# A change to a kernel

A Trainium2 kernel in raw Bass. Each change is traced through the code before it is run; then its result is given, and at the end why.

## The inputs

From the reference program:

~~~python
D_MODEL = 1024
BATCH = 1
SEQ = 512
DEPTH = 1
DEC_BATCH = 8
DEC_SEQ = 1
PAST_LEN = 2048
PAGE_SIZE = 128
PLE_DIM = 256
D_FF = 2816
EPS = 1e-6
H_GLA = 4
DK_GLA = 64
DV_GLA = 128
GLA_RANK = 16
GLA_GATE_TEMP = 16.0
GLA_CHUNK = 64
H_NSA = 8
G_NSA = 2
R_NSA = H_NSA // G_NSA
D_NSA = 64
CMP_LEN = 32
CMP_STRIDE = 16
CMP_HIDDEN = 128
SEL_BLOCK = 64
N_SELECT = 16
WINDOW = 512
Q_BLOCK = 128
FORCE_SCORE = 1e4
NEG_INF = -1e30
ATTN_SCALE = D_NSA ** -0.5
ROPE_THETA = 500000.0
ROPE_DIM = D_NSA // 4
MIX_WIDTH = H_GLA * DV_GLA + H_NSA * D_NSA
IN_SPLITS = (H_GLA * DK_GLA, H_GLA * DK_GLA, H_GLA * DV_GLA, H_GLA * DV_GLA, GLA_RANK,
             H_NSA * D_NSA, 6 * G_NSA * D_NSA, 3 * H_NSA)
IN_COLS = sum(IN_SPLITS)
kernel_name = 'hymba_gla_nsa_macaron_decoder_step'
~~~

The reference program's inputs, by name, type and shape:

~~~text
x_prompt: float32 [1, 512, 1024]
x_sample: float32 [8, 1, 1024]
cache_nsa: float32 [1, 160, 128, 4, 2, 64]
state_win: float32 [1, 8, 512, 2, 2, 64]
state_gla: float32 [1, 8, 4, 64, 128]
page_table: int32 [8, 16]
p_prompt: float32 [1, 1, 512, 256]
p_sample: float32 [1, 8, 1, 256]
ffn1_norm_pre: float32 [1, 1024]
ffn1_norm_post: float32 [1, 1024]
ffn1_w_in: float32 [1, 1024, 5632]
ffn1_w_out: float32 [1, 2816, 1024]
mix_norm_pre: float32 [1, 1024]
mix_norm_post: float32 [1, 1024]
w_mix_in: float32 [1, 1024, 2856]
w_gla_a2: float32 [1, 16, 256]
b_gla_a: float32 [1, 256]
gla_out_norm: float32 [1, 128]
cmp_pos_k: float32 [1, 32, 64]
w_cmp_k1: float32 [1, 2048, 128]
w_cmp_k2: float32 [1, 128, 64]
cmp_pos_v: float32 [1, 32, 64]
w_cmp_v1: float32 [1, 2048, 128]
w_cmp_v2: float32 [1, 128, 64]
w_mix_out: float32 [1, 1024, 1024]
ffn2_norm_pre: float32 [1, 1024]
ffn2_norm_post: float32 [1, 1024]
ffn2_w_in: float32 [1, 1024, 5632]
ffn2_w_out: float32 [1, 2816, 1024]
ple_norm_pre: float32 [1, 1024]
ple_w_gate: float32 [1, 1024, 1024]
ple_w_proj: float32 [1, 256, 1024]
ple_norm_post: float32 [1, 1024]
~~~

## The kernel

This version passes the check below. Parts that the changes do not touch are left out, as marked.

~~~python
from contextlib import ExitStack
import numpy as np
import concourse.bass as bass
from concourse import mybir
F32 = mybir.dt.float32
I32 = mybir.dt.int32
ACT = mybir.ActivationFunctionType
ALU = mybir.AluOpType
AX_X = mybir.AxisListType.X
P = 128
D_MODEL, D_FF, PLE_DIM = 1024, 2816, 256
SEQ, NB = 512, 8
T = SEQ + NB
HT = T // 2
KC = D_MODEL // P
FC = D_FF // P
GW = 256
EPS = 1e-6
H_GLA, DK, DV, RANK = 4, 64, 128, 16
H_NSA, G, R, D = 8, 2, 4, 64
PAST, PAGE = 2048, 128
NPG = PAST // PAGE
CMP_LEN, STRIDE, HIDDEN = 32, 16, 128
SELB, N_SEL, WINDOW = 64, 16, 512
NCP = (SEQ - CMP_LEN) // STRIDE + 1
NCS = (PAST + 1 - CMP_LEN) // STRIDE + 1
# ... lines 27 to 33 left out
QG, KG, VG, RG, QN, KCM, VCM, KSL, VSL, KWN, VWN = 0, 2, 4, 8, 12, 16, 17, 18, 19, 20, 21
NT = SEQ // P
# ... lines 36 to 72 left out
def build(nc, ins, outs, consts):
    ctx = ExitStack()
    with ctx:
        def sb(name, cols, dt=F32, parts=P):
            return ctx.enter_context(nc.sbuf_tensor(name, [parts, cols], dt))
        def sem(name):
            return ctx.enter_context(nc.semaphore(name))
        banks = ctx.enter_context(nc.psum_tensor("banks", [P, 8, 512], F32))
        ARENA = 53080
        arena = sb("arena", ARENA)
# ... lines 83 to 89 left out
        def at(o, *dims):
            n = int(np.prod(dims))
            v = arena[:, o:o + n]
            if len(dims) == 1:
                return v
            names = "abcde"[:len(dims)]
            return v.rearrange(f"p ({' '.join(names)}) -> p {' '.join(names)}",
                               **{k: d for k, d in zip(names, dims)})
# ... lines 98 to 102 left out
        hid = at(o_hid, FC, T)
        win = at(o_win, 4, KC, GW)
        wout = at(o_wout, 2, FC, GW)
        ident = at(cut(P), P)
# ... lines 107 to 122 left out
        vcm = at(cut((NB + 1) * P), NB + 1, P)
# ... lines 124 to 128 left out
        kvs = at(cut(6 * P), 6, P)[0:NB]
# ... lines 130 to 156 left out
        o_b = o_wout
# ... lines 158 to 171 left out
        pts = at(o_hid + KCM * T, 16, 64)
# ... lines 173 to 175 left out
        pct, pcgt = at(o_m + 256, 64), at(o_m + 320, 64)
# ... lines 177 to 266 left out
        def sp_mixer_small(sp):
            sp.dma_start(wa2[0:RANK], ins["w_gla_a2"][0]).then_inc(small_loaded, 16)
            sp.dma_start(overlap[0:NCS], consts["overlap"]).then_inc(small_loaded, 16)
# ... lines 270 to 347 left out
        def pool_mixer_prep(pool):
# ... lines 349 to 353 left out
            for q in range(6):
                if q >= 2:
                    pool.wait_ge(roped, q - 1)
                pool.tensor_tensor(sq2[:, q % 2], hid[:, ROPE[q]], rope_c, ALU.mult).then_inc(cos_made, 1)
        def act_mixer_prep(act, link):
            act.wait_ge(proj_ready, 23)
            act.activation(halves(ag[0:56]), pair(4)[0:56], ACT.Copy).then_inc(proj_kept_a, 1)
# ... lines 361 to 369 left out
        def dve_mixer_prep(dve, link):
            dve.wait_ge(rope_loaded, 80)
            for q in range(6):
# ... lines 373 to 378 left out
                dve.tensor_tensor(rope_out(q), v, sq2[:, q % 2], ALU.add).then_inc(roped, 1)
            for hp in range(2):
                dve.wait_ge(z_ready, hp + 1)
                dve.tensor_scalar(halves(la[:, hp]), pair(4 + 2 * hp), cols[:, COL_BA + hp:COL_BA + hp + 1], None,
                                  ALU.add).then_inc(z_read, 1)
# ... lines 384 to 408 left out
        def pe_turn(pe):
# ... lines 410 to 418 left out
            for i in range(NT):
                pe.transpose(banks[:, 7, 24 * i:24 * i + 24], ag[32:56, i * P:(i + 1) * P], ident[32:56, 32:56])
            pe.transpose(banks[0:NB, 7, 96:120], ag[32:56, SEQ:T], ident[32:56, 32:56]).then_inc(turned, 1)
# ... lines 422 to 433 left out
        def pe_hidden(pe, bank, kind, n):
            src = xv if kind else xk
            for m in range(16):
                rhs = src.rearrange("p g (n s) -> p g n s", s=8)[:, :, m // 8:m // 8 + n, m % 8]
                mm = pe.matmul(banks[:, bank, 0:2 * n].rearrange("p (g n) -> p g n", g=G), w1[:, kind, m, :], rhs,
                               start=(m == 0), stop=(m == 15))
            mm.then_inc(ring_filled, 1)
        def pe_second(pe, bank, kind, n):
            for g in range(G):
                h = hk[:, kind, g * n:(g + 1) * n]
                if kind == 0:
                    mm = pe.matmul(banks[D * g:D * g + D, bank, 0:n], w2[:, 0, :], h, start=True, stop=True)
                else:
                    mm = pe.matmul(banks[0:n, bank, g * D:g * D + D], h, w2[:, 1, :], start=True, stop=True)
            mm.then_inc(ring_filled, 1)
        def pe_position(pe):
# ... lines 450 to 452 left out
            for kind, o in ((0, COL_PK), (1, COL_PV)):
                for m in range(16):
                    mm = pe.matmul(banks[:, 4, kind:kind + 1], w1[:, kind, m, :], cols[:, o + m:o + m + 1],
                                   start=(m == 0), stop=(m == 15))
            mm.then_inc(ckv_ready, 1)
        def pe_sample(pe, b, first=False, last_b=False):
            for qd in range(4):
                pe.wait_ge(kvr_made, 4 * b + qd + 1)
                for kind in range(3):
                    u = 3 * qd + kind
                    free(pe, b, u, first)
                    for tile in range(2):
                        for x in range(2):
# ... lines 466 to 468 left out
                            tr = pe.transpose(banks[:, u % 4, c:c + P], src, ident)
                    tr.then_inc(ring_filled, 1)
# ... lines 471 to 483 left out
            pe_hidden(pe, 0, 0, NCS)
            pe_hidden(pe, 2, 1, NCS)
            scores(range(2, 4)).then_inc(sel_scored, 1)
            pe.wait_ge(ring_a, 8 * b + 7)
            pe_second(pe, 1, 0, NCS)
            pe.wait_ge(ring_a, 8 * b + 8)
            pe_second(pe, 3, 1, NCS)
        def pe_cache(pe):
# ... lines 492 to 495 left out
            for kind, src in ((0, KCM), (1, VCM)):
                free(pe, NB, kind, False)
                for g in range(G):
                    for t in range(2):
                        mm = pe.matmul(banks[D * t:D * t + D, kind, g * 256:(g + 1) * 256], ident[:, D * g:D * g + D],
                                       hid[:, src, 0:SEQ].rearrange("p (n t) -> p n t", t=2)[:, :, t],
                                       start=True, stop=True)
                mm.then_inc(ring_filled, 1)
# ... lines 504 to 511 left out
        def read_turn(copy, b, u):
            kind, qd = u % 3, u // 3
            if kind < 2:
                return copy((xv if kind else xk)[:, :, qd * 256:(qd + 1) * 256],
                            banks[:, u % 4, :].rearrange("p (g c) -> p g c", g=G)).then_inc(ring_v if u % 2 else ring_a, 1)
# ... lines 517 to 521 left out
        def act_cache(act, link):
            act.wait_ge(ckv_ready, 1)
            link(act.activation(ckv, banks[:, 4, 0:2], ACT.Copy))
            act.sem_inc(ckv_made, 1)
            def copy(o, i):
                return act.activation(o, i, ACT.Copy)
            with act.Fori(0, NB) as b:
# ... lines 529 to 531 left out
                for kind in range(2):
                    act.wait_ge(ring_filled, 16 * b + 13 + kind)
                    act_gelu(act, 2 * kind, kind, NCS)
            act.wait_ge(ring_filled, 16 * NB + 1)
            copy(xk[:, :, 0:256], banks[:, 0, :].rearrange("p (g c) -> p g c", g=G)).then_inc(ring_a, 1)
# ... lines 537 to 539 left out
        def dve_cache(dve, link):
# ... lines 541 to 543 left out
            def sample(b, first=False):
# ... lines 545 to 551 left out
                copy(kct[:, bass.ds(b, 1)].rearrange("p o c -> p (o c)"), banks[:, 1, 0:NCS]).then_inc(ring_v, 1)
                dve.wait_ge(ring_filled, 16 * b + 16)
                copy(vcm[0:NCS, bass.ds(b, 1)].rearrange("p o c -> p (o c)"), banks[0:NCS, 3, 0:P]).then_inc(ring_v, 1)
# ... lines 555 to 558 left out
            copy(xv[:, :, 0:256], banks[:, 1, :].rearrange("p (g c) -> p g c", g=G)).then_inc(ring_v, 1)
# ... lines 560 to 562 left out
            copy(vcm[0:NCP, NB], banks[0:NCP, 1, 0:P]).then_inc(ring_v, 1)
# ... lines 564 to 575 left out
        def pe_window(pe):
            for b in range(NB + 1):
                if b < NB:
# ... lines 579 to 584 left out
                    for w in range(NT):
                        tr = pe.transpose(banks[:, b % 2, w * P:(w + 1) * P], kwin[:, b % 2, w], ident)
                    tr.then_inc(kwin_turned, 1)
                if b >= 1:
# ... lines 589 to 596 left out
                    mm = pe.matmul(banks[0:64, 2, :], q, kwts[:, (b - 1) % 2], start=(b == 1), stop=(b == NB))
                    mm.then_inc(win_scored, 1)
            for col, key in ((0, KWN), (1, KSL)):
                for b in range(NB):
                    pe.matmul(banks[0:64, 3, col:col + 1], at(o_qbrot, 9, 64)[:, b], hid[:, key, SEQ + b:SEQ + b + 1],
                              start=(b == 0), stop=(b == NB - 1))
            for b in range(NB):
                mm = pe.matmul(banks[0:64, 3, 8:8 + NCS], at(o_qbraw, 9, 64)[:, b], kct[:, b], start=(b == 0), stop=(b == NB - 1))
            mm.then_inc(rest_scored, 1)
        def act_window(act, link):
            act.wait_ge(sel_scored, NB)
            act.wait_ge(kvr_made, 4 * NB)
            for k in range(4):
                act.activation(ssel[:, k * 512:(k + 1) * 512], banks[0:64, 4 + k, :], ACT.Copy).then_inc(sel_kept, 1)
            act.activation(ea.rearrange("p b h -> p h b"), la[:, :, SEQ:T], ACT.Exp, scale=1.0 / 16.0).then_inc(ea_made, 1)
            for b in range(NB):
# ... lines 613 to 615 left out
                act.activation(kwts[:, b % 2], banks[:, b % 2, :], ACT.Copy).then_inc(kwt_made, 1)
# ... lines 617 to 620 left out
        gla_stored, rows_stored, st_stored = sem("gla_stored"), sem("rows_stored"), sem("st_stored")
# ... lines 622 to 624 left out
        ptw = at(o_m, NT, 64)
        pn = at(o_m + 484, 2, NB)[0:64]
        pnt = at(o_qbraw, 2, 64)[0:NB]
        o_dec = o_win + 5120
        dec = at(o_dec, 3, 2, NT)
# ... lines 630 to 649 left out
        def dve_maxima(dve, link):
# ... lines 651 to 653 left out
            link(dve.tensor_reduce(st[:, 0:1], banks[0:64, 3, 8:8 + NCS], X, ALU.max))
# ... lines 655 to 670 left out
        def dve_select(dve, link):
# ... lines 672 to 675 left out
            link(dve.tensor_tensor(imp, imp, forced[0:64, 1], ALU.add))
# ... lines 677 to 682 left out
            link(dve.tensor_tensor(cmps[:, 0], cmps[:, 0], cmps[:, 1], ALU.add))
            link(dve.tensor_reduce(rank, cmps[:, 0], X, ALU.add))
# ... lines 685 to 689 left out
            for t in range(2):
                link(dve.tensor_tensor(sv[:, :, t], sv[:, :, t], mask, ALU.add))
# ... lines 692 to 700 left out
        def act_exps(act):
            act.wait_ge(cmp_max, 1)
            act.activation(pcs, banks[0:64, 3, 8:8 + NCS], ACT.Exp, bias=st[:, 1:2], scale=SCALE,
# ... lines 704 to 706 left out
        def act_keep_cmp(act):
            act.wait_ge(cmp_turned, 1)
            act.activation(at(o_m + 256, P)[0:NCS], banks[0:NCS, 0, 0:P], ACT.Copy).then_inc(pct_made, 1)
# ... lines 710 to 712 left out
        def act_keep_probs(act):
            for k, (o, i) in enumerate((
                    (pts[:, 0:8].rearrange("p a c -> p (a c)"), banks[:, 1, :]),
                    (pts[:, 8:16].rearrange("p a c -> p (a c)"), banks[:, 4, :]),
                    (ptw.rearrange("p a c -> p (a c)"), banks[:, 5, 0:256]),
                    (pnt.rearrange("p a c -> p (a c)"), banks[0:NB, 5, 256:256 + P]))):
                act.wait_ge(p_turned, min(k, 2) + 1)
                act.activation(o, i, ACT.Copy).then_inc(pt_made, 1)
        def pe_turn_cmp(pe):
            pe.wait_ge(cmp_probs, 1)
            pe.transpose(banks[0:NCS, 0, 0:64], pcs, ident[0:64, 0:64])
            pe.transpose(banks[0:NCS, 0, 64:128], pcg, ident[0:64, 0:64]).then_inc(cmp_turned, 1)
        def pe_importance(pe):
            pe.wait_ge(pct_made, 1)
            pe.matmul(banks[0:64, 1, 0:NSB], pct[0:NCS], overlap[0:NCS], start=True, stop=True).then_inc(imp1_ready, 1)
            pe.wait_ge(imp1_kept, 1)
            pe.matmul(banks[0:64, 1, 0:NSB], group_sum[0:64], imp1, start=True, stop=True).then_inc(imp_ready, 1)
        def pe_turn_sample_probs(pe):
            pe.wait_ge(sel_probs, 1)
            pe.wait_ge(win_probs, 1)
            for j in range(16):
                tr = pe.transpose(banks[:, 4 if j // 8 else 1, j % 8 * 64:(j % 8 + 1) * 64], ssel[:, j * P:(j + 1) * P],
                                  ident[0:64, 0:64])
                if j % 8 == 7:
                    tr.then_inc(p_turned, 1)
            for w in range(NT):
                pe.transpose(banks[:, 5, w * 64:(w + 1) * 64], sw[:, w * P:(w + 1) * P], ident[0:64, 0:64])
            for k in range(2):
                tr = pe.transpose(banks[0:NB, 5, 256 + k * 64:256 + (k + 1) * 64], pn[:, k], ident[0:64, 0:64])
            tr.then_inc(p_turned, 1)
# ... lines 743 to 748 left out
        def dve_decay(dve, link):
            for hp in range(2):
                for c in range(NT):
                    x = slice(c * P, (c + 1) * P)
                    dve.tensor_tensor_scan(gb[:, hp, x], la[:, hp, x], la[:, hp, x], 0.0, ALU.add, ALU.bypass).then_inc(dscan, 1)
            dve.wait_ge(dscan, 8)
            for hp in range(2):
                for c in range(NT):
                    x = slice(c * P, (c + 1) * P)
                    dve.tensor_scalar(e1[:, hp, x], gb[:, hp, x], gb[:, hp, c * P + 63:c * P + 64], None,
                                      ALU.subtract).then_inc(b_ready, 1)
        def dve_decayed(dve, link):
            dve.wait_ge(e_ready, 1)
            link(dve.tensor_copy(dec[:, 2], e1.rearrange("p h (c t) -> p h c t", c=NT)[:, :, :, P - 1]))
            dve.scalar_tensor_tensor(out=e1, in0=hid[:, QG:QG + 2, 0:SEQ], scalar=DK ** -0.5, in1=e1,
                                     op0=ALU.mult, op1=ALU.mult).then_inc(qk_ready, 1)
            dve.tensor_tensor(e2, hid[:, KG:KG + 2, 0:SEQ], e2, ALU.mult).then_inc(qk_ready, 1)
        def dve_sample_states(dve, link):
            for b in range(NB):
# ... lines 768 to 770 left out
                for h in range(H_GLA):
                    hp, x = h // 2, slice(DK * (h % 2), DK * (h % 2) + DK)
                    dve.scalar_tensor_tensor(out=sst[x, b, hp], in0=banks[x, 4 + b % 2, h * DV:(h + 1) * DV],
                                             scalar=hid[x, KG + hp, SEQ + b:SEQ + b + 1], in1=sst[x, b, hp],
                                             op0=ALU.mult, op1=ALU.add).then_inc(vb_used, 1)
                if b == 3:
                    dve_decayed(dve, link)
        def dve_gla_chunk(dve, link, c):
# ... lines 779 to 786 left out
            for hp in range(2):
# ... lines 788 to 790 left out
                else:
                    link(dve.tensor_scalar(gs[:, hp], gs[:, hp], dec[:, 1, hp, c:c + 1], None, ALU.mult))
                    link(dve.scalar_tensor_tensor(out=gs[:, hp], in0=kv, scalar=dec[:, 2, hp, c:c + 1], in1=gs[:, hp],
                                                  op0=ALU.mult, op1=ALU.add))
            dve.sem_inc(kv_used, 1)
            if c < NT - 1:
# ... lines 797 to 803 left out
        def dve_gla_norm(dve, link, h):
# ... lines 805 to 807 left out
            link(dve.scalar_tensor_tensor(out=hid[:, VG + h], in0=hid[:, VG + h], scalar=cols[:, COL_GO:COL_GO + 1],
                                          in1=v, op0=ALU.mult, op1=ALU.mult))
            dve.wait_ge(gsilu, h + 1)
            dve.tensor_tensor(hid[:, RG + h], hid[:, RG + h], hid[:, VG + h], ALU.mult).then_inc(mix_g, 1)
        def act_decay(act, link):
            T16 = 1.0 / 16.0
            act.wait_ge(b_ready, 8)
            g4 = gb.rearrange("p h (c t) -> p h c t", c=NT)
# ... lines 816 to 819 left out
        def act_keep_keys(act):
            for k in range(2):
                act.wait_ge(kf_turned, k + 1)
                act.activation(kft[:, 2 * k:2 * k + 2].rearrange("p c h d -> p (c h d)"), banks[:, k, :], ACT.Copy).then_inc(kf_made, 1)
        def act_gla_chunk(act, c):
            for hh in range(2):
                act.wait_ge(o_ready, 2 * c + hh + 1)
                act.activation(hid[:, VG + hh:VG + hh + 3:2, c * P:(c + 1) * P],
                               banks[:, 6 + hh, 0:256].rearrange("p (c t) -> p c t", c=2), ACT.Copy).then_inc(o_kept, 1)
        def act_sample_out(act):
            act.wait_ge(os_ready, 1)
            for hh in range(2):
                act.activation(hid[:, VG + hh:VG + hh + 3:2, SEQ:T],
                               banks[:, 3, 0:4 * NB].rearrange("p (c b h) -> p c b h", c=2, h=2)[:, :, :, hh], ACT.Copy,
                               scale=DK ** -0.5).then_inc(os_kept, 1)
        def act_gate(act):
            act.wait_ge(proj_kept_v, 6)
            act.wait_ge(proj_kept_a, 6)
            for h in range(H_GLA):
                act.activation(hid[:, RG + h], hid[:, RG + h], ACT.Silu).then_inc(gsilu, 1)
        def act_gla_norm(act):
            act.wait_ge(os_kept, 2)
            act.wait_ge(o_kept, 8)
            for h in range(2):
                act.activation(sq2[:, h], hid[:, VG + h], ACT.Square).then_inc(gsq, 1)
            for h in range(H_GLA):
                act.wait_ge(gstat, h + 1)
                if h < 2:
                    act.activation(sq2[:, h], hid[:, VG + h + 2], ACT.Square).then_inc(gsq, 1)
                act.activation(halves(head_root[h]), pair(2 if h % 2 else 6), ACT.Sqrt, bias=eps_col,
                               scale=float(D_MODEL // DV)).then_inc(groot, 1)
        def pe_gla_keys(pe):
            pe.wait_ge(qk_ready, 2)
            for k in range(2):
                for c in range(2):
                    for hp in range(2):
                        x = (2 * k + c) * P
                        tr = pe.transpose(banks[:, k, (2 * c + hp) * P:(2 * c + hp + 1) * P], e2[:, hp, x:x + P], ident)
                tr.then_inc(kf_turned, 1)
        def pe_gla_scores(pe, c):
            x = slice(c * P, (c + 1) * P)
# ... lines 861 to 864 left out
            for hh in range(2):
                r_ = slice(DK * hh, DK * hh + DK)
                for hp in range(2):
                    mm = pe.matmul(banks[:, 4 + hh, hp * P:(hp + 1) * P], e2[r_, hp, x], e1[r_, hp, x], start=True, stop=True)
                mm.then_inc(a_ready, 1)
# ... lines 870 to 874 left out
            for hh in range(2):
                for hp in range(2):
                    h = 2 * hp + hh
                    mm = pe.matmul(banks[DK * hh:DK * hh + DK, 2, hp * P:(hp + 1) * P],
                                   kft[:, c, hp, DK * hh:DK * hh + DK], vtok[:, c, h * DV:(h + 1) * DV],
                                   start=True, stop=True)
            mm.then_inc(kv_ready, 1)
        def pe_gla_out(pe, c):
            x = slice(c * P, (c + 1) * P)
# ... lines 884 to 888 left out
            for hh in range(2):
                pe.wait_ge(att_made, 2 * c + hh + 1)
                r_ = slice(DK * hh, DK * hh + DK)
                for hp in range(2):
                    h = 2 * hp + hh
                    o = banks[:, 6 + hh, hp * P:(hp + 1) * P]
                    mm = pe.matmul(o, vtok[:, c, h * DV:(h + 1) * DV], att[:, h], start=True, stop=(c == 0))
                    if c > 0:
                        mm = pe.matmul(o, gsd[r_, hp], e1[r_, hp, x], start=False, stop=True)
                mm.then_inc(o_ready, 1)
        def pe_sample_gla(pe):
            pe.wait_ge(qg_made, 2)
            for hp in range(2):
                for b in range(NB):
                    o = 2 * (hp * NB + b)
                    mm = pe.matmul(banks[:, 3, o:o + 2], sst[:, b, hp], qg_pair[:, hp, b], start=True, stop=True)
            mm.then_inc(os_ready, 1)
        def pe_gla_norm(pe):
            pe.wait_ge(o_kept, 8)
            pe.wait_ge(os_kept, 2)
            pe.wait_ge(kv_used, NT)
            for h in range(H_GLA):
# ... lines 911 to 913 left out
                for a in range(2):
                    mm = pe.matmul(banks[:, (2 if h % 2 else 6) + a, 0:HT], ones, sq2[:, h % 2, a * HT:(a + 1) * HT], start=True, stop=True)
                mm.then_inc(gstat, 1)
# ... lines 917 to 951 left out
        def tile_units(i):
            return [("c", i, 0)] + [(kind, i, r) for r in range(R) for kind in ("s", "w")]
# ... lines 954 to 957 left out
        SAMPLE_AT = tuple(range(5, 5 + 4 * NB, 4))
        before = lambda u, kinds: sum(x[0] in kinds for x in UNITS[:u])
        place = lambda i: TILES.index(i) % 2
# ... lines 961 to 966 left out
        amx8, acf8 = small[:, 50:58], at(o_b + 10801, 8)
        def pe_scores(pe, u):
            kind, i, r = UNITS[u]
            q = slice(i * P, (i + 1) * P)
# ... lines 971 to 975 left out
            for g in range(G):
                rows_ = slice(D * g, D * g + D)
                b = 2 * (u % 2) + g
                if kind == "c":
                    for r in range(R):
                        mm = pe.matmul(banks[:, b, r * NCP:(r + 1) * NCP], hid[rows_, QN + r, q], kct[rows_, NB, 0:NCP],
                                       start=True, stop=True)
                else:
                    which = 0 if kind == "s" else 1
                    key = keys_g1[:, which] if g else hid[:, (KSL, KWN)[which]]
                    mm = pe.matmul(banks[:, b, 0:(i + 1) * P], qr[:, r, q], key[:, 0:(i + 1) * P], start=True, stop=True)
            mm.then_inc(s_scored, 1)
        def pe_turn_probs(pe, u):
            kind, i, r = UNITS[u]
            pe.wait_ge(p_scaled, 2 * (u + 1))
            if u:
# ... lines 992 to 998 stand in the diff
                else:
                    for j in range(i + 1):
                        tr = pe.transpose(banks[:, 4 + g, j * P:(j + 1) * P], pr[:, u % 2, g, j * P:(j + 1) * P], ident)
            tr.then_inc(t_done, 1)
        def pe_values(pe, u):
            kind, i, r = UNITS[u]
# ... lines 1005 to 1007 left out
            if kind == "s" and r == 0 and TILES.index(i) >= 2:
                pe.wait_ge(ao_kept, TILES.index(i) - 1)
            for g in range(G):
                o = banks[D * g:D * g + D, 6 + place(i), r * P:(r + 1) * P]
                if kind == "s":
                    pe.matmul(o, vcm[0:NCP, NB, D * g:D * g + D], ptc[place(i)][0:NCP, g, r * P:(r + 1) * P],
                              start=True, stop=False, skip_group_check=True)
                for j in range(i + 1):
                    mm = pe.matmul(o, kvtok[:, j, 3 if kind == "s" else 5, D * g:D * g + D],
                                   prt[:, u % 2, g, j * P:(j + 1) * P], start=False, stop=(kind == "w" and j == i),
                                   skip_group_check=True)
            mm.then_inc(pv_done, 1)
        def pe_attention(pe):
# ... lines 1021 to 1025 left out
            for u in range(len(UNITS)):
                if u + 2 < len(UNITS):
                    pe_scores(pe, u + 2)
                pe_turn_probs(pe, u)
                if u:
                    pe_values(pe, u - 1)
                if u in SAMPLE_AT:
# ... lines 1033 to 1038 stand in the diff
                kind, i, r = UNITS[u]
                b = 2 * (u % 2)
                dve.wait_ge(s_scored, u + 1)
                if kind == "c":
                    c, n = cp[place(i)], before(u, "c")
                    if n >= 2:
                        dve.wait_ge(t_done, UNITS.index(("c", TILES[n - 2], 0)) + 1)
                    add = cmp_add[:, i].unsqueeze(1).broadcast_to([P, R, NCP])
                    for g in range(G):
                        dve.tensor_tensor(c[:, g], banks[:, b + g, 0:R * NCP].rearrange("p (r n) -> p r n", r=R), add,
                                          ALU.add).then_inc(c_read, 1)
# ... lines 1050 to 1052 left out
                    dve.tensor_tensor(c8, c8, amx8.unsqueeze(2).broadcast_to([P, G * R, NCP]), ALU.subtract).then_inc(c_sub, 1)
                else:
                    d = banks[:, b:b + 2, i * P:(i + 1) * P]
                    link(dve.tensor_tensor(d, d, causal_add.unsqueeze(1).broadcast_to([P, 2, P]), ALU.add))
                    m = slice(2 * (u % 2), 2 * (u % 2) + 2)
                    link(dve.tensor_reduce(amx[:, m], banks[:, b:b + 2, 0:(i + 1) * P], AX_X, ALU.max))
                    dve.tensor_scalar(anm[:, m], amx[:, m], -SCALE, None, ALU.mult).then_inc(m_made, 1)
            def scales(u):
                kind, i, r = UNITS[u]
                if kind == "c":
                    dve.wait_ge(c_exp, before(u, "c") + 1)
                    c8 = cp[place(i)].rearrange("p g r n -> p (g r) n")
                    link(dve.tensor_reduce(acf8, c8, AX_X, ALU.add))
                    link(dve.reciprocal(acf8, acf8))
                    link(dve.tensor_tensor(acf8, acf8, gates[:, i, 0:24:3], ALU.mult))
                    link(dve.tensor_tensor(c8, c8, cmp_ok[:, i].unsqueeze(1).broadcast_to([P, G * R, NCP]), ALU.mult))
                    dve.tensor_tensor(c8, c8, acf8.unsqueeze(2).broadcast_to([P, G * R, NCP]), ALU.mult).then_inc(p_scaled, 2)
                else:
# ... lines 1071 to 1075 left out
                    for g in range(G):
# ... lines 1077 to 1080 left out
            for u in range(len(UNITS)):
                scales(u)
                if u in NORM_AT:
                    dve_gla_norm(dve, link, NORM_AT.index(u))
                if u + 2 < len(UNITS):
                    maxima(u + 2)
        def act_attention(act):
            def exps(u):
# ... lines 1089 to 1097 left out
                for g in range(G):
# ... lines 1099 to 1101 left out
            def keep_turned_probs(u):
                kind, i, r = UNITS[u]
                if kind == "c":
# ... lines 1105 to 1107 left out
                    act.activation(ptc[place(i)][0:NCP], banks[0:NCP, 4:6, :], ACT.Copy).then_inc(pt_kept, 1)
                else:
                    users = [v for v in range(u) if v % 2 == u % 2 and UNITS[v][0] != "c"]
                    if users:
                        act.wait_ge(pv_done, before(users[-1], "sw") + 1)
                    act.activation(prt[:, u % 2, :, 0:(i + 1) * P], banks[:, 4:6, 0:(i + 1) * P], ACT.Copy).then_inc(pt_kept, 1)
            def keep_out(i):
                act.wait_ge(pv_done, before(last_of(i), "sw") + 1)
                act.activation(hid[:, QN:QN + R, i * P:(i + 1) * P],
# ... lines 1117 to 1125 stand in the diff
                act.wait_ge(t_done, u + 1)
                keep_turned_probs(u)
                for i in TILES:
                    if last_of(i) == u - 2:
                        keep_out(i)
                if u + 2 < len(UNITS):
                    exps(u + 2)
                if u in SAMPLE_AT:
                    keep_sample(SAMPLE_AT.index(u))
            for i in TILES:
                if last_of(i) >= len(UNITS) - 2:
                    keep_out(i)
# ... lines 1138 to 1143 stand in the diff
            eng.wait_ge(o_ready, 2 * NT)
            eng.wait_ge(o_kept, 2 * NT)
            eng.wait_ge(gla_stored, 32)
            def sample(b):
                for pg in range(NPG):
                    n = eng.value_load(ptab[0:1, bass.ds(b * NPG + pg, 1)], min_val=0, max_val=cache.shape[0] - 1)
                    eng.dma_start(vbuf[s][64 * (pg % 2):64 * (pg % 2) + 64, pg // 2],
                                  cache[bass.ds(n, 1), :, :, 3 * P:4 * P].rearrange("o p t c -> p (o t) c")).then_inc(v_loaded[s], 16)
                eng.dma_start(vwbuf[s], ins["state_win"][0, bass.ds(b, 1)].rearrange("o (w p) v g d -> p (o w) v (g d)", p=P)[:, :, 1])\
                    .then_inc(v_loaded[s], 16)
            sample(s)
            with eng.Fori(1, NB // 2) as i:
                eng.wait_ge(so_used, 2 * i + s - 1)
# ... lines 1157 to 1176 stand in the diff
        yo_turned, yo_a, yo_v, y_stored = sem("yo_turned"), sem("yo_a"), sem("yo_v"), sem("y_stored")
        o_kv = o_kvtok
        pstage = at(o_kv, 5, PLE_DIM)
        pT = at(o_kv + 5 * PLE_DIM, 2, T)
        wp = at(o_wout, 2, D_MODEL)
        yo = at(o_n, 2, D_MODEL)
        def pool_stores(pool):
# ... lines 1184 to 1189 left out
            pool.dma_start(outs["nsa_rows_sample"].rearrange("l b s k g d -> (l b s) (k g d)"),
                           kvs[:, 0:4].rearrange("p k c -> p (k c)")).then_inc(rows_stored, 16)
            ws = outs["win_sample"].rearrange("l b s k g d -> (l b) s (k g d)")
            pool.dma_start(ws[:, WINDOW - 1, :], kvs[:, 4:6].rearrange("p k c -> p (k c)")).then_inc(rows_stored, 16)
# ... lines 1194 to 1201 left out
            for hh in range(2):
                x = slice(DK * hh, DK * hh + DK)
                pool.tensor_copy(qg_pair[x, :, :, hh], hid[x, QG:QG + 2, SEQ:T]).then_inc(qg_made, 1)
# ... lines 1205 to 1212 left out
            for w, chunk in enumerate((KSL, KWN)):
                for made in (lambda: pool.memset(keys_g1[0:D, w], 0.0),
                             lambda: pool.tensor_copy(keys_g1[D:P, w], hid[D:P, chunk, 0:SEQ]),
                             lambda: pool.memset(hid[D:P, chunk, 0:SEQ], 0.0)):
# ... lines 1217 to 1220 left out
            for hh in range(2):
                pool.dma_start(outs["gla_sample"][0].rearrange("b (c h) d e -> h d (b c) e", h=2)[hh],
                               sst[DK * hh:DK * hh + DK].rearrange("p b c e -> p (b c) e")).then_inc(st_stored, 16)
# ... lines 1224 to 1230 left out
            pool.wait_ge(st_stored, 32)
# ... lines 1232 to 1235 left out
        def sp_out_weights(sp, groups):
            wo = ins["w_mix_out"][0]
            for q in groups:
                sp.wait_ge(rest_scored, 1) if q < 2 else sp.wait_ge(pv_done, 2 * R * NT)
                c = slice(q * GW, (q + 1) * GW)
                sp.dma_start(win[:, q, 0:4], wo[0:512, c].rearrange("(k p) n -> p k n", p=P)).then_inc(win_loaded[q], 16)
                for g in range(G):
                    sp.dma_start(win[D * g:D * g + D, q, 4:8],
# ... lines 1244 to 1250 stand in the diff
            sp.wait_ge(st_stored, 32)
            sp_ffn_out(sp, 1, ins["ffn2_w_out"][0], first=True)
            sp_ffn_in(sp, 1, ins["ffn2_w_in"][0], lambda e: e.wait_ge(y_ready, 16))
            sp_ffn_out(sp, 1, ins["ffn2_w_out"][0], first=False)
            wg = ins["ple_w_gate"][0].rearrange("(k p) n -> p k n", p=P)
            for q in range(4):
# ... lines 1257 to 1261 left out
            for i in range(NT + 1):
                sp.wait_ge(yo_a, i + 1)
                sp.wait_ge(yo_v, i + 1)
                if i < NT:
                    sp.dma_start(yp[:, i], yo[:, i % 2]).then_inc(y_stored, 16)
                else:
                    sp.dma_start(outs["y_sample"].rearrange("b s d -> (b s) d"), yo[0:NB, i % 2]).then_inc(y_stored, 16)
# ... lines 1269 to 1275 stand in the diff
                    pe.wait_ge(win_loaded[m // 2], win_base["out"][m // 2] + 48)
                if m >= 4:
                    pe.wait_ge(y_kept, Y0["out"] + m - 3)
                pe_chunk(pe, 2 * (m % 4), lambda k: win[:, m // 2, k, m % 2 * P:(m % 2 + 1) * P], hid[:, RG:RG + KC], KC)\
                    .then_inc(y_ready, 1)
            pe.wait_ge(y_kept, Y0["out"] + KC)
            pe_post_stats(pe, 1)
            pe.wait_ge(p_loaded, 32)
            for c in range(2):
                for i in range(NT):
                    tr = pe.transpose(banks[:, 2 + c, i * P:(i + 1) * P], pstage[:, i, c * P:(c + 1) * P], ident)
            for c in range(2):
                tr = pe.transpose(banks[:, 4, c * NB:(c + 1) * NB], pstage[0:NB, 4, c * P:(c + 1) * P], ident[0:NB, 0:NB])
            tr.then_inc(p_turned2, 1)
            pe.wait_ge(p_kept, 1)
        def act_embedding(act):
            act.wait_ge(p_turned2, 1)
            act.activation(pT[:, :, 0:SEQ], banks[:, 2:4, :], ACT.Copy)
            act.activation(pT[:, :, SEQ:T], banks[:, 4, 0:2 * NB].rearrange("p (c t) -> p c t", c=2), ACT.Copy).then_inc(p_kept, 1)
# ... lines 1295 to 1307 left out
        def act_ple(act):
            def square(m):
                act.wait_ge(ple_y, m + 1)
                act.wait_ge(ysq_used, Y0["ple"] + m - 1)
                act.activation(sq2[:, m % 2], hid[:, m], ACT.Square).then_inc(y_kept, 1)
# ... lines 1313 to 1320 left out
        def dve_ple(dve):
            y0 = Y0["ple"]
            def total(m):
# ... lines 1324 to 1327 left out
                else:
                    dve.tensor_tensor(ssum, ssum, sq2[:, m % 2], ALU.add).then_inc(ysq_used, 1)
            for m in range(KC):
                dve.wait_ge(u_ready, 44 + m + 1)
                dve.wait_ge(sig_made, m + 1)
                dve.tensor_tensor(halves(hid[:, m]), halves(gtmp2 if m % 2 else gtmp), pair(4 * (m % 2) + 2), ALU.mult).then_inc(ple_y, 1)
# ... lines 1334 to 1338 left out
        def pe_outputs(pe):
            pe.wait_ge(h_ready, 5 * KC)
            pe.wait_ge(rs_read, 8)
            for i in range(NT + 1):
                m = P if i < NT else NB
# ... lines 1344 to 1346 left out
                for c in range(KC):
                    tr = pe.transpose(banks[0:m, 2 * (i % 2) + c // 4, c % 4 * P:(c % 4 + 1) * P], hT[:, c, i * P:i * P + m], ident)
                tr.then_inc(yo_turned, 1)
        def keep_outputs(eng, copy, sem_, half):
            for i in range(NT + 1):
                m = P if i < NT else NB
# ... lines 1353 to 1357 left out
        def _(sp):
# ... lines 1359 to 1361 left out
            sp.dma_start(ident, consts["ident"]).then_inc(x_loaded, 16)
# ... lines 1363 to 1376 left out
            for j in range(PROJ_G):
# ... lines 1378 to 1381 left out
                if j in (6, 7):
                    for rr in range(2):
                        for g in range(G):
                            c0 = C_QN + g * R * D + (2 * (j - 6) + rr) * D
                            sp.dma_start(win[:, j % 4, :, rr * P + g * D:rr * P + (g + 1) * D],
                                         wm[:, :, c0:c0 + D]).then_inc(win_loaded[j % 4], 16)
# ... lines 1388 to 1417 left out
        def pe_ffn(pe, n):
# ... lines 1419 to 1438 left out
            for m in range(KC):
# ... lines 1440 to 1443 left out
                pe_chunk(pe, 2 * (m % 4), lambda k: wout[:, m // 2 % 2, k, m % 2 * P:(m % 2 + 1) * P], hid, FC)\
                    .then_inc(y_ready, 1)
        @block.tensor
        def _(pe):
            xs = at(o_wout, 5, D_MODEL)
            pe.wait_ge(x_loaded, 48)
            for c in range(KC):
                pe.transpose(banks[:, 7, c * NB:(c + 1) * NB], xs[0:NB, 4, c * P:(c + 1) * P], ident[0:NB, 0:NB])
            for c in range(KC):
                if c >= 4:
                    pe.wait_ge(h_ready, c - 3)
                for i in range(NT):
                    last = pe.transpose(banks[:, c % 4, i * P:(i + 1) * P], xs[:, i, c * P:(c + 1) * P], ident)
                last.then_inc(x_turned, 1)
            pe.wait_ge(rows_loaded, 12 * 16)
            pe.transpose(banks[:, 6, 0:NCOL], at(o_n, P)[0:NCOL], ident[0:NCOL, 0:NCOL]).then_inc(cols_turned, 1)
# ... lines 1460 to 1516 left out
        def act_keep_y(act, phase):
            y0 = Y0[phase]
            for m in range(KC):
                act.wait_ge(y_ready, y0 + m + 1)
                act.activation(halves(nT[:, m]), pair(2 * (m % 4)), ACT.Copy)
# ... lines 1522 to 1525 left out
        def _(act):
# ... lines 1527 to 1538 left out
            for m in range(0, 2 * PROJ_G, 2):
                act.wait_ge(proj_ready, m + 1)
                act.activation(halves(hid[:, m]), pair(2 * (m % 4)), ACT.Copy).then_inc(proj_kept_a, 1)
            act_mixer_prep(act, link)
            keep_turned(act, lambda o, i: act.activation(o, i, ACT.Copy), kept_a, 0)
# ... lines 1544 to 1560 left out
            keep_outputs(act, lambda o, i: act.activation(o, i, ACT.Copy), yo_a, 0)
# ... lines 1562 to 1576 left out
        def dve_sum_squares(dve, phase, k):
            y0 = Y0[phase]
            for m in range(KC):
# ... lines 1580 to 1582 left out
                else:
                    dve.wait_ge(ysq_used, y0 + m)
                    last = dve.tensor_tensor(ssum, ssum, sq2[:, m % 2], ALU.add).then_inc(ysq_used, 1)
            dve.wait_ge(ysq_used, y0 + KC)
            dve.sem_inc(ssum_ready, 1)
        def dve_post_norm(dve, link, k, gi, y=None):
            dve_rs(dve, link, k)
            y = nT if y is None else y
            for c in range(KC):
                link(dve.scalar_tensor_tensor(out=y[:, c], in0=y[:, c], scalar=gains[:, gi, c:c + 1], in1=rs,
                                              op0=ALU.mult, op1=ALU.mult))
                dve.tensor_tensor(hT[:, c], hT[:, c], y[:, c], ALU.add).then_inc(h_ready, 1)
        def dve_ffn(dve, n):
            def chunk(k, kk, c):
                dve.wait_ge(u_ready, k + 1)
                dve.wait_ge(silu_ready, k + 1)
                dve.tensor_tensor(hid[:, kk], gtmp, pair(4 * c + 2), ALU.mult).then_inc(hid_ready, 1)
# ... lines 1600 to 1607 left out
        def _(dve):
# ... lines 1609 to 1612 left out
            link(dve.tensor_copy(hT[:, :, SEQ:T], banks[:, 7, 0:KC * NB].rearrange("p (c t) -> p c t", c=KC)))
            for c in range(KC):
                dve.wait_ge(x_turned, c + 1)
                dve.tensor_copy(hT[:, c, 0:SEQ], banks[:, c % 4, :]).then_inc(h_ready, 1)
# ... lines 1617 to 1627 left out
            for m in range(1, 2 * PROJ_G, 2):
                dve.wait_ge(proj_ready, m + 1)
                dve.tensor_copy(halves(hid[:, m]), pair(2 * (m % 4))).then_inc(proj_kept_v, 1)
            dve_mixer_prep(dve, link)
            keep_turned(dve, dve.tensor_copy, kept_v, 1)
            dve_cache(dve, link)
            dve_decay(dve, link)
# ... lines 1635 to 1640 stand in the diff
            dve_pre_norm(dve, link, 4, 4)
            dve_ffn(dve, 1)
            dve_sum_squares(dve, "ffn2", 2)
            dve_post_norm(dve, link, 5, 5)
            dve.wait_ge(h_ready, 4 * KC)
            dve_pre_norm(dve, link, 6, 6)
            dve_ple(dve)
            dve_post_norm(dve, link, 7, 7, hid)
# ... lines 1649 to 1653 left out
OUTS = [("y_prompt", (1, SEQ, D_MODEL)), ("y_sample", (NB, 1, D_MODEL)),
        ("nsa_rows_prompt", (1, 1, SEQ, 4, G, D)), ("win_prompt", (1, 1, WINDOW, 2, G, D)),
        ("gla_prompt", (1, 1, H_GLA, DK, DV)), ("nsa_rows_sample", (1, NB, 1, 4, G, D)),
        ("win_sample", (1, NB, WINDOW, 2, G, D)), ("gla_sample", (1, NB, H_GLA, DK, DV))]
# ... lines 1658 to 1674 left out
~~~

## The check

Each version is built for the chip and then run in the instruction-level simulator with its race detector on. The run must end, and the outputs must be finite and agree with the reference within bounds. A version can fail by a data race, a semaphore race, a deadlock, NaN or inf, wrong values, a read of memory that it has not written, or a refusal by the build. The simulator fills memory that was never written with NaN and refuses most reads of bytes that still belong to an earlier tile.

## Change 1, to the kernel above

~~~diff
--- before.py
+++ after.py
@@ -992,7 +992,7 @@
                 pe.wait_ge(pt_kept, u)
             for g in range(G):
                 if g == 1 and u - 1 in SAMPLE_AT:
-                    pe.wait_ge(so_kept, G * (SAMPLE_AT.index(u - 1) + 1))
+                    pe.wait_ge(so_kept, SAMPLE_AT.index(u - 1) + 1)
                 if kind == "c":
                     for r in range(R):
                         tr = pe.transpose(banks[0:NCP, 4 + g, r * P:(r + 1) * P], cp[place(i)][:, g, r], ident)
@@ -1033,6 +1033,7 @@
                     pe.wait_ge(pt_kept, u + 1)
                     pe_sample_values(pe, SAMPLE_AT.index(u))
             pe_values(pe, len(UNITS) - 1)
+            pe_sample_turn(pe)
         def dve_attention(dve, link):
             dve.wait_ge(late_loaded, 48)
             def maxima(u):
@@ -1117,9 +1118,9 @@
                                banks[:, 6 + place(i), :].rearrange("p (r t) -> p r t", r=R), ACT.Copy).then_inc(ao_kept, 1)
             def keep_sample(b):
                 act.wait_ge(so_used, b + 1)
-                for g in range(G):
-                    x = slice(D * g, D * g + D)
-                    act.activation(hid[x, QN:QN + R, SEQ + b], banks[x, 5, R * g:R * g + R], ACT.Copy).then_inc(so_kept, 1)
+                if b == 0:
+                    act.wait_ge(st_stored, 32)
+                act.activation(so_tok[:, b], banks[0:H_NSA, 5, 0:P], ACT.Copy).then_inc(so_kept, 1)
             exps(0)
             exps(1)
             for u in range(len(UNITS)):
@@ -1138,6 +1139,7 @@
         vbuf = [at(o_b + 2560 * s, 8, 2, P) for s in range(2)]
         vwbuf = [at(o_b + 2560 * s + 2048, NT, P) for s in range(2)]
         v_loaded = [sem("v_loaded0"), sem("v_loaded1")]
+        so_ready, mix_s = sem("so_ready"), sem("mix_s")
         so_used, so_kept, vload_begun = sem("so_used"), sem("so_kept"), sem("vload_begun")
         def load_values(eng, s):
             cache = ins["cache_nsa"][0].rearrange("n (p t) k g d -> n p t (k g d)", t=2)
@@ -1157,20 +1159,32 @@
                 if s:
                     eng.sem_inc(vload_begun, 1)
                 sample(2 * i + s)
+        so_tok = at(o_b + 6640, NB, P)[0:H_NSA]
         def pe_sample_values(pe, b):
             s = b % 2
-            o, x = banks[:, 5, 0:H_NSA], slice(H_NSA * b, H_NSA * b + H_NSA)
-            def add(w, v, **flags):
-                return pe.matmul(o, w, v, **{"start": False, "stop": False, **flags})
-            add(kvs[:, 3], pnt[:, 0, x], start=True)
-            add(kvs[:, 5], pnt[:, 1, x])
-            add(vcm[0:NCS, b], pcgt[0:NCS, x])
+            o, x = banks[0:H_NSA, 5, 0:P], slice(H_NSA * b, H_NSA * b + H_NSA)
+            def add(p, v, **flags):
+                return pe.matmul(o, p, v, **{"start": False, "stop": False, **flags})
+            add(pnt[:, 0, x], kvs[:, 3], start=True)
+            add(pnt[:, 1, x], kvs[:, 5])
+            add(pcgt[0:NCS, x], vcm[0:NCS, b])
             pe.wait_ge(v_loaded[s], 16 * (NPG + 1) * (b // 2 + 1))
             for j in range(16):
-                add(vbuf[s][:, j // 2, j % 2], pts[:, j, x])
+                add(pts[:, j, x], vbuf[s][:, j // 2, j % 2])
             for w in range(NT):
-                mm = add(vwbuf[s][:, w], ptw[:, w, x], stop=(w == NT - 1))
+                mm = add(ptw[:, w, x], vwbuf[s][:, w], stop=(w == NT - 1))
             mm.then_inc(so_used, 1)
+        def pe_sample_turn(pe):
+            pe.wait_ge(so_kept, NB)
+            for b in range(NB):
+                tr = pe.transpose(banks[:, 5, H_NSA * b:H_NSA * b + H_NSA], so_tok[:, b], ident[0:H_NSA, 0:H_NSA])
+            tr.then_inc(so_ready, 1)
+        def dve_sample_out(dve):
+            dve.wait_ge(so_ready, 1)
+            for g in range(G):
+                x = slice(D * g, D * g + D)
+                dve.tensor_copy(hid[x, QN:QN + R, SEQ:T],
+                                banks[x, 5, 0:64].rearrange("p (b h r) -> p h r b", h=G, r=R)[:, g]).then_inc(mix_s, 1)
         p_loaded, p_turned2, p_kept = sem("p_loaded"), sem("p_turned2"), sem("p_kept")
         sig_made, ple_y = sem("sig_made"), sem("ple_y")
         wp_loaded = sem("wp_loaded")
@@ -1244,7 +1258,7 @@
                                  wo[512 + g * 256:512 + (g + 1) * 256, c].rearrange("(r d) n -> d r n", d=D)).then_inc(win_loaded[q], 16)
         def sp_rest(sp):
             sp.wait_ge(rows_stored, 80)
-            sp.wait_ge(so_kept, G * NB)
+            sp.wait_ge(so_kept, NB)
             sp.wait_ge(pv_done, 2 * R * NT)
             sp.dma_start(pstage[:, 0:4], ins["p_prompt"][0, 0].rearrange("(i p) d -> p i d", p=P)).then_inc(p_loaded, 16)
             sp.dma_start(pstage[0:NB, 4], ins["p_sample"][0].rearrange("b s d -> (b s) d")).then_inc(p_loaded, 16)
@@ -1269,7 +1283,7 @@
                 sp.wait_ge(y_stored, 16 * (i + 1))
         def pe_out(pe):
             pe.wait_ge(ao_kept, NT)
-            pe.wait_ge(so_kept, G * NB)
+            pe.wait_ge(mix_s, 2)
             pe.wait_ge(mix_g, 4)
             for m in range(KC):
                 if m % 2 == 0:
@@ -1635,6 +1649,7 @@
             dve_sample_states(dve, link)
             dve_gla_and_softmaxes(dve, link)
             dve_attention(dve, link)
+            dve_sample_out(dve)
             dve_sum_squares(dve, "out", 1)
             dve_post_norm(dve, link, 3, 3)
             dve.wait_ge(h_ready, 3 * KC)
~~~

### Trace

1. Hunks in order.
- `pe_turn_probs`: the `so_kept` wait falls from `G * (index + 1)` to `index + 1` (bank 5).
- `pe_attention`: `pe_sample_turn(pe)` is added after the last `pe_values`.
- `keep_sample`: two copies into `hid` become one copy of `banks[0:8, 5, 0:128]` into `so_tok[:, b]`, with a wait on `st_stored` at b = 0.
- New semaphores `so_ready` and `mix_s`.
- New buffer `so_tok = at(o_b + 6640, NB, P)[0:H_NSA]`; `pe_sample_values` swaps its operands, so the output is [8, 128]; new `pe_sample_turn` and `dve_sample_out`.
- `sp_rest`: `so_kept` target 16 becomes 8.
- `pe_out`: waits `mix_s` 2 in place of `so_kept` 16.
- DVE stream: `dve_sample_out` after `dve_attention`.

2. Counts of `so_kept`. `act.activation(so_tok[:, b], ...).then_inc(so_kept, 1)` gives one increment a sample, 8 in all. UNITS has 4 tiles of 1 + 8 units, 36. `SAMPLE_AT` is 5, 9, ..., 33. At u = 6 the PE waits for 1, at u = 22 (sample 4) for 5, at u = 34 (sample 7) for 8. Each equals the increments made by the copy of that same sample, so bank 5 is read out before the g = 1 transposes write it again. These counts close.

3. Does the swapped product have legal shapes? `pnt[:, 0, x]` is [8, 8] and `kvs[:, 3]` is [8, 128], so K = 8, M = 8, N = 128. `pcgt[0:127, x]` with `vcm[0:127, b]` gives K = 127; `pts[:, j, x]` with `vbuf[s][:, j // 2, j % 2]` gives K = 128; `ptw[:, w, x]` with `vwbuf[s][:, w]` likewise. Output is 512 bytes a partition in one bank. The first matmul has `start=True` and the last `stop=True`. The Trainium skill's PSUM page says a first matmul clears the bits of the bank on the written quadrant, here bank 5, partitions 0-31. Before it stands `pe.wait_ge(pt_kept, u + 1)`, so ScalarE has already taken the probabilities. No other group is open in bank 5. Legal and complete.

4. Values through the turn. `pe_sample_turn` takes `so_tok[:, b]`, [8, 128], with `ident[0:8, 0:8]`, into `banks[:, 5, 8b:8b+8]`: b = 0 fills columns 0-7, b = 4 fills 32-39, b = 7 fills 56-63. `dve_sample_out` reads `banks[x, 5, 0:64]` as (b h r), picks h = g and yields [64, 4, 8], the shape of `hid[x, QN:QN + R, SEQ:T]`. Column 8b + 4g + r is the one the old code took with `R * g:R * g + R`. The new layout gives the same values.

5. Is bank 5 free at the turn, and is it safe afterwards? `pe.wait_ge(so_kept, NB)` orders the last sample copy. The probabilities of unit 35 are copied by ScalarE before `pe_values(35)` can use them; its wait is in lines 1005-1007, which are left out. Afterwards `pe_out` reaches bank 5 at m = 2 (`2 * (m % 4)` = 4, so banks 4 and 5), behind `pe.wait_ge(mix_s, 2)`, which both DVE copies increment. The read of `hid` columns SEQ:T is behind the same wait.

6. Could the new waits lock? ScalarE at u = 5 waits for `st_stored` 32, from two GpSimd-queue stores of 16 each. Part of that stream (1205-1230) is left out, but the printed stores depend on no sample output. PE waits for `so_kept` 8, reached at u = 33 on ScalarE, which depends on PE work already issued. DVE waits for `so_ready`, issued by PE with no DVE wait between. No cycle in the printed lines.

7. Who else owns `so_tok`'s bytes? `o_b = o_wout`, and so_tok takes relative columns 6640 to 7663. `vbuf` and `vwbuf` take 0 to 5119, so they do not overlap. The added `st_stored` wait points to the sample states as an earlier tenant; its placement is in a left-out line. `wout = at(o_wout, 2, FC, GW)` is 2 x 22 x 256 = 11264 columns, slot 1 being 5632 to 11263. Hence so_tok lies wholly in slot 1 of `wout`, at rows 3.9 to 7.9 of its 22 chunks, on partitions 0-7.

8. When may the weights of the second FFN overwrite it? In `sp_rest` the waits are `rows_stored` 80, `so_kept` 8, `pv_done` 2*R*NT = 32 and `st_stored` 32, then `sp_ffn_out(sp, 1, ins["ffn2_w_out"][0], first=True)`. `pv_done` is incremented by `mm.then_inc(pv_done, 1)` at the end of `pe_values`, once for each of the 32 "s" and "w" units; value 32 is met by the last `pe_values`. The PE stream then runs `pe_sample_turn`, after that increment.

9. Do any of these cover the eight transposes that read so_tok? `so_kept` 8 means only that ScalarE has finished writing so_tok. `pv_done` 32 precedes the transposes in PE program order. `rows_stored` and `st_stored` belong to stores. `so_ready`, the semaphore of the reads, is waited on by the DVE alone, and `mix_s` by the PE alone. In the earlier version `so_kept` 16 ended the last use of this area by the sample path, since its output went straight to `hid`; the change has added a later reader without moving this guard.

10. Could a later wait on the SP queue save it? The `lambda e: e.wait_ge(y_ready, 16)` goes to `sp_ffn_in`, issued after the first `sp_ffn_out`. `sp_out_weights` waits only for `rest_scored` and `pv_done`. The body of `sp_ffn_out` is left out; the explicit guards standing before its call are those of the area's tenants, and none printed names the turn. The DMA pages give no order between an SP transfer and a TensorE read other than a semaphore. The write of `wout` slot 1 and the PE reads of so_tok are therefore unordered on the same bytes.

11. Weighing. Shapes, counts and values agree and no cycle shows. The remaining fault is the weight load into `wout` slot 1 against `pe_sample_turn`'s reads of `so_tok`. The DMA may well land after the eight short transposes, so finite correct values are possible, but a detector of unordered accesses would report the pair whatever the timing. The forecast is a data race, with the left-out body of `sp_ffn_out` as the only reservation.

Verdict before the run: it fails with a data race (chance of passing: 14 in 100).

### Result

The version failed with a data race.

~~~text
RaceCondition: Single-core race (core 0)
WRITE(arena) without proper synchronization with prior op READ(arena) which is PE instruction #3205, but this WRITE is only synchronized with PE instructions through #3204. The current op is SDMA packets on HWDGE queue of SP (qSPDynamicHW) engines 0,1,2,3,4,5,6,7,8,9,10,11,12,13,14,15 (#298 on engine 0).
Prior Instruction I-4363 :  PE Matmult wait:S[so_kept]>=8 out=[dt.float32@banks_set+2560:[[4096, 128], [1, 8]]] in=[dt.float32@arena_set+39216:[[53080, 8], [1, 8]], dt.float32@arena_set+34592:[[53080, 8], [1, 128]]] start_tensor_calc=True stop_tensor_calc=True is_transpose=True tile_size=(32, 128) tile_position=(0, 0) 
Current Instruction I-1406 :  SP DMACopy out=[dt.float32@arena_set+33584:[[53080, 128], [256, 22], [1, 256]]] in=[dt.float32@in_ffn2_w_out_set+256:[[1024, 128], [131072, 22], [1, 256]]] queue=qSPDynamicHW mode=Copy oob_is_err=True cce_op=AluOpType.bypass single_packet=False ant_dge_precooked=True  update:S[wout_loaded1]+=16
~~~

## Trying a fix

Step 9 found this fault. READ #3205 on PE is the first so_tok transpose, with so_kept>=8; PE order through #3204 is what pv_done 32 covers. The WRITE is the SP load into wout slot 1, updating wout_loaded1. The SP queue needs so_ready 1, which the eighth transpose increments.

~~~diff
--- before.py
+++ after.py
@@ -1260,4 +1260,5 @@
             sp.wait_ge(rows_stored, 80)
             sp.wait_ge(so_kept, NB)
+            sp.wait_ge(so_ready, 1)
             sp.wait_ge(pv_done, 2 * R * NT)
             sp.dma_start(pstage[:, 0:4], ins["p_prompt"][0, 0].rearrange("(i p) d -> p i d", p=P)).then_inc(p_loaded, 16)
~~~

The wait on so_ready 1 puts the reported load after all eight reads of so_tok. The semaphore is incremented once, by the last transpose, and the turn needs nothing that sp_rest loads, so the printed lines show no cycle. The left-out lines keep two risks: another tenant of so_tok, and an earlier user of the hid columns that VectorE now writes. Neither is indicated by the message, so a pass is likely. Chance of passing: 87 in 100.

The patched version passed the check.

The run confirms the wait on `so_ready` as a cure in the simulator; the patched version was not run on a chip. The kept `so_kept` wait is redundant, since the turn itself waits for `so_kept` 8. Standing at the head of `sp_rest`, the new wait also holds back the `pstage` loads, which the message does not name. Directly before `sp_ffn_out` would do if `pstage` shares no bytes with `so_tok`; the line that places `o_kvtok` is left out, and that placement of the wait was not run. The change is kept whole.

## Why change 1 failed

A write into a reused buffer must be ordered after the buffer's last reader. This follows from the message and from the Trainium skill's overview page, which calls unsynchronised concurrent access a real hazard. Before the change the sample output went from bank 5 straight to `hid`, so no turn read this area. A chip is exposed too, since only a semaphore orders the SP load after the PE reads; whether the load would ever win is not run.

The trace in hindsight. Steps 8 to 10 decided it, and the message confirms them. Step 4 has one false phrase: "Column 8b + 4g + r is the one the old code took"; the old slice `R * g:R * g + R` took column 4g + r for each sample, with no 8b. The finding does not depend on it. Step 5 rested on the left-out wait before `pe_values`, step 7 inferred the earlier tenant behind `st_stored`, and step 10 left the body of `sp_ffn_out` open. The result settles that last doubt: no wait there covered the read. The patched version, which only adds the `so_ready` wait, shows the rest fit for the simulator.

To carry over. When a change adds a late reader of a buffer that a DMA later overwrites, check that the DMA waits on a semaphore raised by that reader or by something ordered after it. An increment by the buffer's writer, or by earlier work on the reader's engine, does not cover the read.
